# A change to a kernel

A Trainium2 kernel in raw Bass. Each change is traced through the code before it is run; then its result is given, and at the end why.

## The inputs

From the reference program:

~~~python
D_MODEL = 1024
BATCH = 1
SEQ = 256
DEPTH = 2
DEC_BATCH = 8
DEC_SEQ = 1
PAST_LEN = 2048
PAGE_SIZE = 128
MIX_WIDTH = D_MODEL
HG_WIDTH = 3 * D_MODEL // 8
HG_DK = 64
HG_DV = 64
HG_HEADS = HG_WIDTH // HG_DV
RET_WIDTH = 3 * D_MODEL // 8
RET_DV = 64
RET_HEADS = RET_WIDTH // RET_DV
RET_DK = RET_DV // 2
RET_QK = RET_HEADS * RET_DK
S5_WIDTH = MIX_WIDTH - HG_WIDTH - RET_WIDTH
S5_GROUP = 16
S5_GROUPS = S5_WIDTH // S5_GROUP
S5_STATE = 64
D_FF = 4 * D_MODEL
IN_WIDTH = 4 * HG_WIDTH + 2 * RET_QK + 2 * RET_WIDTH + S5_WIDTH
CHUNK = 16
ROPE_BASE = 10000.0
EPS = 1e-5
ALPHA = (2.0 * DEPTH) ** 0.25
BETA = (8.0 * DEPTH) ** -0.25
kernel_name = "hymba_hgrn2_retnet_s5_deepnorm_step"
~~~

The reference program's inputs, by name, type and shape:

~~~text
x_prompt: float32 [1, 256, 1024]
x_sample: float32 [8, 1, 1024]
state_hgrn: float32 [2, 8, 6, 64, 64]
state_ret: float32 [2, 8, 6, 32, 64]
state_s5_re: float32 [2, 8, 16, 64]
state_s5_im: float32 [2, 8, 16, 64]
w_in: float32 [2, 1024, 2944]
hgrn_lb_logits: float32 [2, 384]
hgrn_norm_w: float32 [2, 64]
ret_norm_w: float32 [2, 384]
s5_log_dt: float32 [2, 16]
s5_a_re: float32 [2, 16, 64]
s5_a_im: float32 [2, 16, 64]
s5_b_re: float32 [2, 16, 64, 16]
s5_b_im: float32 [2, 16, 64, 16]
s5_c_re: float32 [2, 16, 16, 64]
s5_c_im: float32 [2, 16, 16, 64]
s5_d: float32 [2, 256]
s5_glu_w: float32 [2, 256, 256]
s5_glu_b: float32 [2, 256]
w_out: float32 [2, 1024, 1024]
ln1_w: float32 [2, 1024]
ln1_b: float32 [2, 1024]
w_up: float32 [2, 1024, 4096]
w_down: float32 [2, 4096, 1024]
ln2_w: float32 [2, 1024]
ln2_b: float32 [2, 1024]
~~~

## The kernel

This version passes the check below. Parts that the changes do not touch are left out, as marked.

~~~python
from contextlib import ExitStack
import numpy as np
import concourse.bass as bass
from concourse import mybir
ALU = mybir.AluOpType
ACT = mybir.ActivationFunctionType
F32 = mybir.dt.float32
F32R = mybir.dt.float32r
U8 = mybir.dt.uint8
DEPTH = 2
D_MODEL = 1024
SEQ = 256
NSAMP = 8
PAST_LEN = 2048
T = SEQ + NSAMP
KT = D_MODEL // 128
HEADS = 6
DV = 64
HG_FT = HEADS * DV // 128
# ... lines 20 to 26 left out
S5_CHUNKS = SEQ // S5_STEP
# ... lines 28 to 52 left out
    return DOWN_A + KT + FF_HALF + (c - DOWN_B) // 2
N_TILES = tile_index(N_CHUNKS - 1) + 1
PV = {}
_at = 0
for _name, _n in (("log_dt", 8), ("a_re", 8), ("a_im", 8), ("d", 2), ("glu_b", 2), ("hg_norm", 1), ("ret_norm", 3),
                  ("ln1_w", 8), ("ln1_b", 8), ("ln2_w", 8), ("ln2_b", 8), ("logits", 3)):
    PV[_name] = (_at, _n)
    _at += _n
N_PV = _at
CV = {}
_at = 0
for _name, _n in (("ident", 128), ("head_mean", 128), ("model_mean", 128), ("cos", T), ("sin", T),
                  ("decay", HEADS * 256), ("k_decay", 512), ("gamma", 2), ("eps", 1), ("pair_sum", 2), ("quad_sum", 4), ("steps", S5_CHUNKS)):
    CV[_name] = (_at, _n)
    _at += _n
N_CV = _at
MATS = 512 + 512 + 512 + 512
PLAN = [{c: [] for c in range(N_CHUNKS)} for _ in range(DEPTH)]
def _plan(step, *names, layers=range(DEPTH)):
    for layer in layers:
        PLAN[layer][step] += names
# ... lines 74 to 83 left out
_plan(10, *[("s5_tab_in", 0, _t) for _t in range(4)], layers=(0,))
_plan(11, *[("s5_tab_near", 0, _h) for _h in range(2)], layers=(0,))
for _l in range(DEPTH):
    _plan(S5_FROM[_l], ("s5_sel",), layers=(_l,))
    _plan(S5_FROM[_l] + 1, ("s5_in", 0), layers=(_l,))
    _plan(S5_FROM[_l] + 2, ("s5_in", 1), layers=(_l,))
    _plan((14, 5)[_l], ("s5_in_sample",), layers=(_l,))
for _l in range(DEPTH):
    _s = LATER[_l]
    _plan(FIRST_LEVEL[_l] - 1, ("hg_first", 0), ("hg_first", 1), layers=(_l,))
    _plan(FIRST_LEVEL[_l], ("hg_first", 2), layers=(_l,))
    for _r in range(1, 7):
        _plan(8 + _s + _r, *[("hg_level", _r, _h) for _h in range(2)], layers=(_l,))
    _plan(11, ("tr_hi", 0), ("tr_hi", 1), ("tr_hi_sample",), ("tr_hk_sample",), layers=(_l,))
    _plan((14, 5)[_l], ("s5_out", 0), layers=(_l,))
    _plan((15, 6)[_l], ("s5_out", 1), layers=(_l,))
    _plan((15, 7)[_l], ("s5_out_sample",), layers=(_l,))
    for _f in range(3):
        _plan(13 + _s + _f, ("hg_kv", _f), layers=(_l,))
    _plan((18, 10)[_l], ("glu", 0), ("glu", 1), layers=(_l,))
    _plan(15 + _s, ("hg_far", 0), ("hg_far", 1), layers=(_l,))
    _plan(16, ("tr_rk", 0), ("tr_rk", 1), ("ret_score", 0), ("ret_score", 1), layers=(_l,))
    _plan(16 + _s, ("tr_hkd", 0), ("tr_hkd", 1), layers=(_l,))
    _plan(17 + _s, *[("hg_o_sample", _f) for _f in range(3)], layers=(_l,))
# ... lines 108 to 114 stand in the diff
_plan(22, ("ret_mu", 0), ("ret_mu", 1), ("ret_mu", 2))
_plan(22, ("hg_rs", 0), ("hg_rs", 1), ("hg_rs", 2), layers=(0,))
_plan(OUT0, ("ret_var",), ("ret_rs", 0), ("ret_rs", 1), ("ret_rs", 2))
_plan(DOWN_B + 5, ("ln2_shift", 0), ("ln2_shift", 1))
SUMMED = KT - 2
_plan(DOWN_B + 13, ("ln2_mu", "sum"))
_plan(N_CHUNKS - 1, ("ln2_mu", KT - 2), ("ln2_sq", "sum"), ("ln2_sq", KT - 2), ("ln2_mu", KT - 1), ("ln2_sq", KT - 1))
_plan(OUT0 + 2, ("ln1_shift", 0))
_plan(OUT0 + 3, ("ln1_shift", 1))
_plan(OUT0 + 6, ("ln1_sq", 0), ("ln1_sq", 1), ("ln1_mu", 2), ("ln1_sq", 2))
_plan(OUT0 + 7, ("ln1_mu", 3), ("ln1_sq", 3))
BEHIND_SEVEN = 4
_plan(UP_A, *[(_n, _k) for _k in range(4, KT) for _n in ("ln1_mu", "ln1_sq")])
# ... lines 128 to 136 stand in the diff
            **{"ln2_" + _n: lambda u: [u[:1]] if u[1] == "sum" else [] for _n in ("mu", "sq")},
            "hg_first": lambda u: [("hg_level", 0, h) for h in range(2)] if u[1] == 0 else []}
UNIT_ORDER = [(_l, u) for _l in range(DEPTH) for c in range(N_CHUNKS) for u in PLAN[_l][c] for u in UNITS_OF.get(u[0], lambda u: [u])(u)]
UNIT_AT = {u: n for n, u in enumerate(UNIT_ORDER)}
BY_ROW_TILE = ("hg_level", "hg_far", "ret_score")
UNITS_DONE = {}
for _at in UNIT_ORDER:
    if _at[1][0] not in BY_ROW_TILE:
        UNITS_DONE[_at] = len(UNITS_DONE) + 1
MIX_BANKS = 4
UNSPLIT = (tuple(_c for _c in range(OUT0 + 2) if _c != RG + 1), tuple(range(12, OUT0 + 2)))
SPLIT = [_n % N_CHUNKS not in UNSPLIT[_n // N_CHUNKS] for _n in range(DEPTH * N_CHUNKS)]
FIRST_SPLIT = [min(_c for _c in range(N_CHUNKS) if _c not in UNSPLIT[_l]) for _l in range(DEPTH)]
BY_POOL = 3
BLOCK = 32
PACKED_LEVELS = 5
def build(nc, xT, weights, vectors, matrices, constants, level_masks, state_hg, state_rt, state_s5,
          y_out, hg_p_out, rt_p_out, s5_p_out, hg_s_out, rt_s_out, s5_s_out):
    with ExitStack() as ctx:
        def sb(name, shape, dt=F32):
            return ctx.enter_context(nc.sbuf_tensor(name, shape, dt))
        def sem(name):
            return ctx.enter_context(nc.semaphore(name))
        w_raw = sb("w_raw", [128, RAW_SLOTS, CHUNK])
        w_high = sb("w_high", [128, SPLIT_SLOTS, CHUNK], F32R)
        w_low = sb("w_low", [128, SPLIT_SLOTS, CHUNK], F32R)
        a_high = sb("a_high", [128, KT, T], F32R)
        a_low = sb("a_low", [128, KT, T], F32R)
        X1 = sb("X1", [128, KT, T])
        MIX = sb("MIX", [128, KT, T])
        rot = sb("rot", [128, 2, S5_TILES, S5_CHUNKS])
        mag_step = sb("mag_step", [128, S5_TILES, S5_CHUNKS])
        s5_near = sb("s5_near", [128, S5_TILES, 128])
        consts = sb("consts", [128, N_CV])
        masks = sb("masks", [128, PACKED_LEVELS, BLOCK], U8)
        vecs = sb("vecs", [128, DEPTH, N_PV])
        mats = sb("mats", [128, MATS])
        s5x0 = sb("s5x0", [128, DEPTH, 2, S5_TILES, NSAMP])
        Cs = sb("Cs", [128, S5_TILES, 32])
        s5xs = sb("s5xs", [128, 2, S5_TILES, NSAMP])
        s5fin = sb("s5fin", [128, 2, S5_TILES])
        par = sb("par", [128, 20, DEPTH, S5_TILES])
        low = sb("low", [128, 8, HG_FT])
        st_p = sb("st_p", [128, 5, DV])
        S_hg = sb("S_hg", [128, HG_FT, NSAMP, DV])
        S_rt = sb("S_rt", [128, 2, NSAMP, DV])
# ... lines 183 to 189 stand in the diff
                def msb(name, shape, dt=F32):
                    return mixers.enter_context(nc.sbuf_tensor(name, shape, dt))
                scratch = msb("scratch", [128, 8448])
                Kg = msb("Kg", [128, HG_FT, T])
                Qg = msb("Qg", [128, HG_FT, T])
# ... lines 195 to 210 left out
        def flat(a, b):
            return scratch[:, a:b]
# ... lines 213 to 220 left out
        P1, P2, P3 = flat(0, 512), flat(512, 1024), flat(1024, 1536)
        U_step = flat(1536, 2048).rearrange("p (q s k) -> p q s k", q=4, s=2)
        s5_end = flat(2048, 3072).rearrange("p (r j k) -> p r j k", r=2, j=S5_TILES)
        s5tmp = flat(0, 256).rearrange("p (i r j t) -> p i r j t", i=2, r=2, j=S5_TILES)
        U_wide = flat(8192, 8256).rearrange("p (h q t) -> p h q t", h=2, q=4)
        kt_hg = flat(0, 768).rearrange("p (a b) -> p a b", a=2)
        far = flat(768, 1536).rearrange("p (a b c) -> p a b c", a=2, b=3)
        kt_rt = flat(3072, 3584).rearrange("p (a b) -> p a b", a=2)
        qs_rt = flat(2048, 3072).rearrange("p (a b v) -> p a b v", a=2, b=NSAMP)
        qdec = [flat(3072 + 1536 * i, 3840 + 1536 * i).rearrange("p (a b) -> p a b", a=3) for i in range(2)]
        kdec = [flat(3840 + 1536 * i, 4608 + 1536 * i).rearrange("p (a b) -> p a b", a=3) for i in range(2)]
# ... lines 232 to 237 stand in the diff
        Gg = X1[:, 3:6, :].rearrange("p a b -> p (a b)")[:, 0:3 * SEQ].rearrange("p (a b) -> p a b", a=3)
        Vf, Y = MIX[:, 0:6, :], MIX[:, 6:8, :]
        sq0 = flat(KT * T, KT * T + T)
        sq_r = flat(KT * T + T, KT * T + 2 * T)
        ln1_shift, ln1_d, ln1_rs = (late[:, 4874 + T * i:4874 + T * i + T] for i in range(3))
        pre_high = [pre_a[:, k, :] for k in range(KT)]
        pre_low = [pre_a[:, KT, :], pre_a[:, KT + 1, :]] + [pre_x[:, WIDE * i:WIDE * i + WIDE] for i in range(KT - 2)]
        sq = flat(0, KT * T).rearrange("p (a b) -> p a b", a=KT)
        def cv(name):
            a, n = CV[name]
            return consts[:, a:a + n]
# ... lines 249 to 254 left out
        ident = cv("ident")
        decay = cv("decay").rearrange("p (h t) -> p h t", h=HEADS)
        k_decay = cv("k_decay").rearrange("p (a b) -> p a b", a=2)
# ... lines 258 to 263 left out
        s5_pow_in = (by_power(flat(6144, 8192)), by_power(MIX[:, :, :].rearrange("p a b -> p (a b)")[:, 0:2048]))
        tab_tmp = (flat(0, 1536), V_tok[:, :, :, :].rearrange("p a b c -> p (a b c)"))
        turns = (flat(6144, 8192), MIX[:, :, :].rearrange("p a b -> p (a b)")[:, 0:2048])
# ... lines 267 to 279 left out
        unit_done = sem("unit_done")
# ... lines 281 to 304 left out
        hrs_ready = sem("hrs_ready")
        rrs_ready = sem("rrs_ready")
# ... lines 307 to 381 left out
        def wait_unit(eng, l, name):
# ... lines 383 to 389 left out
            else:
                eng.wait_ge(unit_done, UNITS_DONE[l, name])
        def bank(l, name):
            return mix_bank[unit_index(l, name) % MIX_BANKS]
# ... lines 394 to 509 left out
        def _(pe):
            def unit(l, name):
                g = unit_index(l, name)
                need(pe, unit_free[g % MIX_BANKS], g // MIX_BANKS)
                return mix_bank[g % MIX_BANKS]
            def s5_tab_in(l, u):
# ... lines 516 to 522 left out
                mm.then_inc(unit_done, 1)
            def s5_tab_near(l, u):
# ... lines 525 to 534 left out
                mm.then_inc(unit_done, 1)
            def s5_sel(l, u):
# ... lines 537 to 542 left out
                mm.then_inc(unit_done, 1)
            def s5_in(l, u):
# ... lines 545 to 549 left out
                for jj in range(4):
                    for r in range(2):
                        at = 256 * r + 64 * jj
                        mm = pe.matmul(b[:, at:at + 64], tab_in[:, 4 * h + jj, r, :], U_step[:, jj, h, :], start=True, stop=True)
                mm.then_inc(unit_done, 1)
            def s5_in_sample(l, u):
# ... lines 556 to 558 left out
                for r in range(2):
                    for h in range(2):
                        at = 64 * r + 32 * h
                        mm = pe.matmul(b[:, at:at + 32], B_s5[:, h, r, :], U_wide[:, h, :, :].rearrange("p q t -> p (q t)"), start=True, stop=True)
                mm.then_inc(unit_done, 1)
            def s5_out(l, u):
# ... lines 565 to 567 left out
                for s in (u[1],):
                    for t in range(S5_STEP):
# ... lines 570 to 572 left out
                        for r in range(2):
                            for q in range(4):
                                o = y5_bank[32 * q:32 * q + 32, s, 64 * t + 1:64 * t + 64]
                                mm = pe.matmul(o, tab_out[:, r, 4 * s + q, t + 1, :], s5_end[:, r, 4 * s + q, 0:63], start=False, stop=(r == 1),
                                               tile_position=(0, 32 * q))
                if u[1]:
                    mm.then_inc(y5_done, 1)
            def s5_out_sample(l, u):
# ... lines 581 to 587 left out
                mm.then_inc(unit_done, 1)
            def transposes(l, u, src, rows, cols):
# ... lines 590 to 592 left out
                mm.then_inc(unit_done, 1)
# ... lines 594 to 617 left out
            def hg_first(l, u):
# ... lines 619 to 626 left out
                for t in range(2):
                    for i in range(4):
                        block = slice(128 * t + BLOCK * i, 128 * t + BLOCK * i + BLOCK)
                        for h in range(2):
                            rows = slice(64 * h, 64 * h + 64)
# ... lines 632 to 638 left out
            def hg_level(l, u):
# ... lines 640 to 646 left out
                for f in range(3):
                    for t in range(2):
                        for i in range(4 if r < PACKED_LEVELS else 2 if r == 5 else 1):
# ... lines 650 to 652 left out
                            for h in range(2):
                                rows = slice(64 * h, 64 * h + 64)
# ... lines 655 to 669 left out
            def hg_state(l, u):
                pe.wait_ge(kt_ready, 2 * l + 2)
                b = unit(l, u)
                for ft in range(3):
                    for t in range(2):
                        for h in (2 * ft, 2 * ft + 1):
                            mm = pe.matmul(b[64 * (h % 2):64 * (h % 2) + 64, 64 * ft:64 * ft + 64], kt_hg[:, t, 64 * h:64 * h + 64],
                                           V_tok[:, t, 0, 64 * h:64 * h + 64], start=(t == 0), stop=(t == 1), tile_position=(0, 64 * (h % 2)))
                mm.then_inc(unit_done, 1)
            def hg_kv(l, u):
# ... lines 680 to 682 left out
                b = unit(l, u)
                for h in range(2):
                    mm = pe.matmul(b[64 * h:64 * h + 64, :].rearrange("p (b v) -> p b v", b=8), ks_tok[:, 128 * ft + 64 * h:128 * ft + 64 * h + 64],
                                   v_own[V_OWN[ft]][:, :, 64 * h:64 * h + 64], start=True, stop=True, tile_position=(0, 64 * h))
                mm.then_inc(unit_done, 1)
            def ret_kv(l, u):
                i = u[1]
                pe.wait_ge(ks_ready, 2 * l + 2)
                b = unit(l, u)
                for h in range(4 * i, min(4 * i + 4, HEADS)):
                    pe.wait_ge(vown_ready, 6 * l + 3 + h // 2 + 1)
                    o = b[32 * (h % 4):32 * (h % 4) + 32, :].rearrange("p (b v) -> p b v", b=8)
                    mm = pe.matmul(o, kr_tok[:, 32 * h:32 * h + 32], v_own[V_OWN[3 + h // 2]][:, :, 64 * (h % 2):64 * (h % 2) + 64],
                                   start=True, stop=True, tile_position=(0, 32 * (h % 4)))
                    if h in (3, 5):
                        mm.then_inc(unit_done, 1)
            def hg_o(l, u):
# ... lines 700 to 704 left out
                b = unit(l, u)
                halves = [(h, b[64 * h:64 * h + 64, :], slice(128 * ft + 64 * h, 128 * ft + 64 * h + 64)) for h in range(2)]
                for h, o, hc in halves:
                    pe.matmul(o[:, 0:128], V_tok[:, 0, 0, hc], near[:, h, ft, 0, :], start=True, stop=True, tile_position=(0, 64 * h))
                for h, o, hc in halves:
                    pe.matmul(o[:, 128:256], V_tok[:, 0, 0, hc], far[:, h, ft, :], start=True, stop=False, tile_position=(0, 64 * h))
                for h, o, hc in halves:
                    mm = pe.matmul(o[:, 128:256], V_tok[:, 1, 0, hc], near[:, h, ft, 1, :], start=False, stop=True, tile_position=(0, 64 * h))
                mm.then_inc(unit_done, 1)
            def hg_o_sample(l, u):
                pe.wait_ge(qshg_ready, l + 1)
                name, ft = u
                b = bank(l, (name,)) if ft else unit(l, (name,))
                for bp in range(NSAMP // 2):
                    at = 2 * (4 * ft + bp)
                    mm = pe.matmul(b[:, at:at + 2], qs_hg[:, ft, 2 * bp:2 * bp + 2, :].rearrange("p b v -> p (b v)"), cv("pair_sum"), start=True, stop=True)
                if ft == 2:
                    mm.then_inc(unit_done, 1)
            def ret_o_sample(l, u):
                pe.wait_ge(qsrt_ready, l + 1)
                name, i = u
                b = bank(l, (name,)) if i else unit(l, (name,))
                for bp in range(NSAMP // 2):
                    at = 16 * i + 4 * bp
                    mm = pe.matmul(b[:, at:at + 4], qs_rt[:, i, 2 * bp:2 * bp + 2, :].rearrange("p b v -> p (b v)"), cv("quad_sum"), start=True, stop=True)
                if i:
                    mm.then_inc(unit_done, 1)
            def ret_score(l, u):
# ... lines 733 to 735 left out
                pair = [(h, unit(l, ("ret_score", h))) for h in (u[1], u[1] + 1)]
                for h, b in pair:
                    q, i = 32 * (h % 4), h // 4
                    pe.matmul(b[:, 0:256], KR[q:q + 32, i, 0:128], QR[q:q + 32, i, 0:256], start=True, stop=True, tile_position=(q, 0))
                for h, b in pair:
                    q, i = 32 * (h % 4), h // 4
                    pe.matmul(b[:, 256:384], KR[q:q + 32, i, 128:256], QR[q:q + 32, i, 128:256], start=True, stop=True,
                              tile_position=(q, 0)).then_inc(score_done[h % 2], 1)
            def ret_state(l, u):
                pe.wait_ge(ktr_ready, 2 * l + 2)
                pe.wait_ge(vtok_ready, 4 * l + 4)
                b = unit(l, u)
                for heads in ((0, 1, 2, 3), (4, 5)):
                    for t in range(2):
                        for h in heads:
                            q, i = 32 * (h % 4), h // 4
                            mm = pe.matmul(b[q:q + 32, 64 * i:64 * i + 64], kt_rt[:, t, 32 * h:32 * h + 32], V_tok[:, t, 1, 64 * h:64 * h + 64],
                                           start=(t == 0), stop=(t == 1), tile_position=(0, q))
                mm.then_inc(unit_done, 1)
            def ret_o(l, u):
# ... lines 756 to 758 left out
                b = unit(l, u)
                halves = [(h, 64 * (h % 2), b[64 * (h % 2):64 * (h % 2) + 64, :], slice(64 * h, 64 * h + 64)) for h in (2 * ft, 2 * ft + 1)]
                for h, at, o, hc in halves:
                    pe.matmul(o[:, 0:128], V_tok[:, 0, 1, hc], RS[:, h, 0:128], start=True, stop=True, tile_position=(0, at))
                for h, at, o, hc in halves:
                    pe.matmul(o[:, 128:256], V_tok[:, 0, 1, hc], RS[:, h, 128:256], start=True, stop=False, tile_position=(0, at))
                for h, at, o, hc in halves:
                    mm = pe.matmul(o[:, 128:256], V_tok[:, 1, 1, hc], RS[:, h, 256:384], start=False, stop=True, tile_position=(0, at))
                mm.then_inc(unit_done, 1)
            def glu(l, u):
                pe.wait_ge(gelu_done, l + 1)
                b = unit(l, u)
                for k in range(2):
                    mm = pe.matmul(b[:, 0:T], glu_w[:, k, 128 * u[1]:128 * u[1] + 128], Y[:, k, :], start=(k == 0), stop=(k == 1))
                mm.then_inc(unit_done, 1)
# ... lines 774 to 809 stand in the diff
                b = unit(l, (name,)) if k == first else bank(l, (name,))
                pe.wait_ge(ready, n)
                mm = pe.matmul(b[:, 0:T], cv("model_mean"), src[:, k, :], start=(k == first), stop=(k == last))
                if k == last:
                    mm.then_inc(unit_done, 1)
            def ln1_shift_(l, u):
# ... lines 816 to 822 left out
            def summed_mean(l, u, sum_ready, tile_sum, ready, src):
                name, k = u
                if k == "sum":
                    b = unit(l, (name,))
                    pe.wait_ge(sum_ready, l + 1)
                    pe.matmul(b[:, 0:T], cv("model_mean"), tile_sum, start=True, stop=False)
                    return
                pe.wait_ge(ready, 8 * l + k + 1)
                mm = pe.matmul(bank(l, (name,))[:, 0:T], cv("model_mean"), src[:, k, :], start=False, stop=(k == KT - 1))
                if k == KT - 1:
                    mm.then_inc(unit_done, 1)
# ... lines 834 to 837 left out
            units = dict(s5_tab_in=s5_tab_in, s5_tab_near=s5_tab_near, s5_sel=s5_sel, s5_in=s5_in, s5_in_sample=s5_in_sample, s5_out=s5_out, s5_out_sample=s5_out_sample, tr_hi=tr_hi, tr_hi_sample=tr_hi_sample,
                         tr_rv=tr_rv, tr_rv_sample=tr_rv_sample, tr_hk_sample=tr_hk_sample, tr_rk_sample=tr_rk_sample, tr_rk=tr_rk, tr_hkd=tr_hkd,
                         hg_first=hg_first, hg_level=hg_level, hg_far=hg_far, hg_state=hg_state, hg_kv=hg_kv, ret_kv=ret_kv, hg_o=hg_o, hg_o_sample=hg_o_sample,
                         ret_o_sample=ret_o_sample, ret_score=ret_score, ret_state=ret_state, ret_o=ret_o, glu=glu, hg_ms=hg_ms, ret_mu=ret_mu,
# ... lines 842 to 929 left out
        def _(act):
            def tile(l, c):
                return dense_tile(act, l, c)
# ... lines 933 to 935 left out
            def copied(s, n, freed):
                act.wait_ge(s, n)
                act.sem_inc(freed, 1)
# ... lines 939 to 953 left out
            def table_copies(l, lx, part):
# ... lines 955 to 959 left out
                else:
                    for h in range(2):
                        b, fu = got(l, ("s5_tab_near", lx, h))
                        bv = b[:, :].rearrange("p (j n) -> p j n", j=4)
                        for i in range(S5_STEP):
                            rows = slice(32 * i, 32 * i + 32)
                            act.activation(s5_near[rows, 4 * h:4 * h + 4, 32 * i:128], bv[rows, :, 32 * i:128], ACT.Copy).then_inc(tab_ready, 1)
                        copied(tab_ready, 12 * lx + 4 * h + 8, fu)
            def near_top(l, r):
                n = 32 if r == 5 else 64
                for h in range(2):
                    b, fu = got(l, ("hg_level", r, h))
                    bv = b[:, 0:6 * n].rearrange("p (f t c) -> p f t c", f=HG_FT, t=2)
                    for at in (0, 64) if r == 5 else (0,):
                        act.activation(near[at:at + n, h, :, :, at + n:at + 2 * n], bv[at:at + n, :, :, :], ACT.Copy).then_inc(near_top_ready, 1)
                    copied(near_top_ready, 10 * l + (2 * h + 2 if r == 5 else 9 + h), fu)
            def near_unpack(l):
                act.wait_ge(near_ready, 10 * l + 10)
                for i in range(4):
                    rows = slice(BLOCK * i, BLOCK * i + BLOCK)
                    act.activation(near[rows, :, :, :, BLOCK * i:BLOCK * i + BLOCK],
                                   near_packed[rows, :, :, :].rearrange("p h (f t) c -> p h f t c", t=2), ACT.Copy).then_inc(near_top_ready, 1)
# ... lines 982 to 984 left out
            def mixer_work(l, c):
                if HF < c <= HF + 3:
# ... lines 987 to 990 left out
                    act.activation(sig_n[:, i, :], p, ACT.Sigmoid, scale=-1.0).then_inc(sig_ready, 1)
                    copied(sig_ready, 6 * l + 2 * i + 2, fr)
                    act.wait_ge(bounds_ready, 1)
                    act.activation(Fg[:, i, :], sig_f[:, i, 0:SEQ], ACT.Identity, scale=one_lb, bias=lb).then_inc(gate_ready, 1)
                    act.activation(Fs[:, i, :], sig_f[:, i, SEQ:T], ACT.Identity, scale=one_lb, bias=lb).then_inc(gate_ready, 1)
                    act.activation(Kg[:, i, :], sig_n[:, i, :], ACT.Copy, scale=one_lb).then_inc(gate_ready, 1)
# ... lines 997 to 1014 left out
                elif c == RQ + 2:
                    p, fr = tile(l, RQ + 1)
                    act.activation(QR[0:64, 1, :], p[0:64], ACT.Copy).then_inc(rqk_ready, 1)
                    act.activation(KR[0:64, 1, :], p[64:128], ACT.Copy, scale=RET_DK ** -0.5).then_inc(rqk_ready, 1)
                    copied(rqk_ready, 4 * l + 3, fr)
                elif c == RQ + 3:
                    p, fr = tile(l, RQ + 2)
                    act.activation(KR[:, 0, :], p, ACT.Copy, scale=RET_DK ** -0.5).then_inc(rqk_ready, 1)
# ... lines 1023 to 1065 left out
                if c == (17, 9)[l]:
                    act.wait_ge(gelarg_ready, l + 1)
                    act.activation(gel, gel, ACT.Sigmoid, scale=GELU_C1).then_inc(gel_ready, 1)
                if c == (19, 11)[l]:
                    for m in range(2):
                        b, fu = got(l, ("glu", m))
                        act.activation(gel[:, m, :], b[:, 0:T], ACT.Sigmoid, bias=pv(l, "glu_b")[:, m:m + 1]).then_inc(gel_ready, 1)
# ... lines 1073 to 1083 left out
                if c == 18 + s:
# ... lines 1085 to 1091 left out
                    for ft in range(3):
                        b, fu = got(l, ("hg_o", ft))
                        act.activation(MIX[:, ft, 0:SEQ], b[:, 0:SEQ], ACT.Copy).then_inc(ohg_copied, 1)
                        copied(ohg_copied, 7 * l + 4 + ft + 1, fu)
                        act.activation(head_sq[:, ft, :], MIX[:, ft, :], ACT.Square).then_inc(hsq_ready, 1)
# ... lines 1097 to 1101 left out
                    copied(stp_ready, 3 * l + 1, fu)
                if c == 19:
                    b, fu = got(l, ("tr_rv_sample",))
                    act.activation(vs_tok[:, 1, :], b[0:NSAMP, 0:384], ACT.Copy).then_inc(vs_ready, 1)
                    copied(vs_ready, 2 * l + 2, fu)
                    b, fu = got(l, ("tr_rk_sample",))
                    act.activation(kr_tok, b[0:NSAMP, 0:256], ACT.Copy).then_inc(ks_ready, 1)
                    copied(ks_ready, 2 * l + 2, fu)
                    for t in range(2):
                        b, fu = got(l, ("tr_rv", t))
                        act.activation(V_tok[:, t, 1, :], b[:, 0:384], ACT.Copy).then_inc(vtok_ready, 1)
                        copied(vtok_ready, 4 * l + 2 + t + 1, fu)
                if c == 21:
                    for ft in range(3):
                        b, fu = got(l, ("ret_o", ft))
                        act.activation(MIX[:, 3 + ft, 0:SEQ], b[:, 0:SEQ], ACT.Copy).then_inc(ort_copied, 1)
                        copied(ort_copied, 11 * l + ft + 1, fu)
# ... lines 1119 to 1121 left out
                    copied(stp_ready, 3 * l + 3, fu)
                if c == 22:
                    b, fu = got(l, ("ret_o_sample",))
# ... lines 1125 to 1131 left out
                    copied(ort_copied, 11 * l + 11, fu)
                if c == 20 + s:
                    head_root(l, ("hg_ms",), 0, hsd_ready)
                if c == 23:
                    for ft in range(3):
                        act.wait_ge(orc_ready, 3 * l + ft + 1)
# ... lines 1138 to 1146 stand in the diff
            def mixer_end(l):
                act.wait_ge(chunk_done, l * N_CHUNKS + N_IN)
                for i in (0, 1, 2):
                    split_a(l, i, hmix_ready, 3 * l + i + 1)
                for i in (6, 7):
# ... lines 1152 to 1156 left out
            def ln1_columns(l):
                at, _ = PV["ln1_w"]
                act.activation(pre_a[:, 0:KT, T:WIDE].rearrange("p k j -> p j k"), vecs[:, l, at:at + 2 * KT].rearrange("p (j k) -> p j k", j=2), ACT.Copy).then_inc(columns_ready, 1)
            def ln1_scaled(l, m):
                act.wait_ge(xc_ready, 8 * l + m + 1)
                act.activation(pre_high[m][:, 0:T], X1[:, m, :], ACT.Copy, scale=pv(l, "ln1_w")[:, m:m + 1]).then_inc(prehigh_ready, 1)
            def ln1_square(l, m):
                act.activation(sq[:, m, :], X1[:, m, :], ACT.Square).then_inc(xsq_ready, 1)
            def ln1_mean(l):
# ... lines 1166 to 1168 left out
                copied(mean_ready, 2 * l + 2, fu)
            def ln1_deviation(l):
                act.wait_ge(var_ready, l + 1)
                act.activation(sq0, sq_r, ACT.Sqrt, bias=cv("eps")).then_inc(deviation_ready, 1)
            def ln1_step(l, c):
                if c == OUT0 + 4:
                    b, fu = got(l, ("ln1_shift",))
                    act.activation(ln1_shift, b[:, 0:T], ACT.Copy, scale=float(KT / 2)).then_inc(shift_ready, 1)
                    copied(shift_ready, l + 1, fu)
                    ln1_columns(l)
                for at, tiles in ((OUT0 + 5, (0, 1, 2)), (OUT0 + 6, (3, 4)), (OUT0 + 7, (5, 6)), (OUT0 + 7, (7,))):
                    if c == at:
# ... lines 1181 to 1186 left out
            def ln1_output(l, m):
                act.wait_ge(xn_ready, 8 * l + m + 1)
                act.activation(X1[:, m, :], X1[:, m, :], ACT.Identity, bias=pv(l, "ln1_b")[:, m:m + 1]).then_inc(x1_ready, 1)
# ... lines 1190 to 1194 left out
            def ln2_step(l, c):
                k = c - DOWN_B
                if k == 6:
                    b, fu = got(l, ("ln2_shift",))
                    act.activation(ln1_shift, b[:, 0:T], ACT.Copy, scale=float(KT / 2)).then_inc(shift2_ready, 1)
# ... lines 1200 to 1205 left out
            def norm(l):
# ... lines 1207 to 1212 left out
                act.activation(sq0, sq_r, ACT.Sqrt, bias=cv("eps")).then_inc(deviation2_ready, 1)
                for m in range(KT):
                    act.wait_ge(scaled2_ready, 8 * l + m + 1)
                    to, done = (a_high, ahigh_ready) if l + 1 < DEPTH else (X, y_ready)
                    act.activation(to[:, m, :], X[:, m, :], ACT.Identity, bias=pv(l, "ln2_b")[:, m:m + 1]).then_inc(done, 1)
            def ln2_output(l, m):
                act.wait_ge(a_ready, 24 * (l + 1) + m + 1)
                act.activation(X[:, m, :], X[:, m, :], ACT.Identity, bias=pv(l, "ln2_b")[:, m:m + 1]).then_inc(x2_ready, 1)
# ... lines 1221 to 1224 left out
            def linear_hidden(l, m):
                n = 16 * l + m
                act.wait_ge(linear_ready, n + 1)
                act.activation(relu[:, m % 2, :], relu[:, m % 2, :], ACT.Relu, scale=-1.0, bias=row_sums[:, m % 2, 1:2]).then_inc(linear_relu, 1)
# ... lines 1229 to 1302 left out
        def _(dve):
            last = {"sem": None, "n": 0}
            count = {}
            def put(ins, s=None):
                s = dve_step if s is None else s
                count[s.name] = count.get(s.name, 0) + 1
                ins.then_inc(s, 1)
                last["sem"], last["n"] = s, count[s.name]
# ... lines 1311 to 1321 left out
            def tile(l, c):
                return dense_tile(dve, l, c)
            tt, ts, stt, cp = dve.tensor_tensor, dve.tensor_scalar, dve.scalar_tensor_tensor, dve.tensor_copy
# ... lines 1325 to 1380 left out
            def s5_tables(l):
# ... lines 1382 to 1414 left out
                both, one = [128, 2, 8, 32], [128, 8, 32]
# ... lines 1416 to 1454 left out
            def s5_half(l, h):
# ... lines 1456 to 1468 left out
                for r in range(2):
                    at = slice(256 * r, 256 * r + 256)
# ... lines 1471 to 1567 left out
            def rotary(l, X_):
# ... lines 1569 to 1571 left out
                put(tt(X_[:, :, :], X_[:, :, :], cv("cos").unsqueeze(1).broadcast_to([128, 2, T]), ALU.mult))
                chain(tt(sw, sw, cv("sin").unsqueeze(1).broadcast_to([128, 2, T]), ALU.mult))
# ... lines 1574 to 1580 left out
            def hgrn_sample_decay(l):
                dve.wait_ge(states_loaded, 32 * (l + 1))
                S = S_hg[:, :, :, :].rearrange("p a b v -> p (a b) v")
                put(tt(S, S, Fs[:, :, :].rearrange("p a b -> p (a b)").unsqueeze(2).broadcast_to([128, 24, DV]), ALU.mult))
# ... lines 1585 to 1590 left out
            def hgrn_sample_q(l):
                settle()
                for ft in range(3):
                    put(tt(qs_hg[:, ft, :, :], S_hg[:, ft, :, :], Qg[:, ft, SEQ:T].unsqueeze(2).broadcast_to([128, NSAMP, DV]), ALU.mult),
                        qshg_ready if ft == 2 else None)
            def ret_sample_add(l, i):
# ... lines 1597 to 1599 left out
                put(stt(S, S, cv("gamma")[0:n, i:i + 1], b[0:n, :], ALU.mult, ALU.add), srt_ready)
                free(fu)
            def ret_sample_q(l):
                settle()
                for i in range(2):
                    put(tt(qs_rt[:, i, :, :], S_rt[:, i, :, :], QR[:, i, SEQ:T].unsqueeze(2).broadcast_to([128, NSAMP, DV]), ALU.mult),
                        qsrt_ready if i == 1 else None)
            def ret_scores(l, h):
                b, fu = got(l, ("ret_score", h))
                put(tt(RS[:, h, 0:256], b[:, 0:256], decay[:, h, :], ALU.mult))
                put(tt(RS[:, h, 256:384], b[:, 256:384], decay[:, h, 0:128], ALU.mult), rs_ready)
                free(fu)
            def ret_k_decay(l, t):
                b, fu = got(l, ("tr_rk", t))
# ... lines 1614 to 1622 stand in the diff
                    b, fu = got(l, (name, ft))
                    put(tt(MIX[:, 3 * w + ft, :], MIX[:, 3 * w + ft, :], b[:, 0:T], ALU.mult), ready)
                    free(fu)
            def mixer_work(l, c):
                if c in (S5_FROM[l] + 2, S5_FROM[l] + 3):
# ... lines 1628 to 1719 left out
            def columns_low(l, ks):
                at, _ = PV["ln1_w"]
# ... lines 1722 to 1913 left out
def _pack_weights(w_in, w_out, w_up, w_down):
    a = 384
    seg = {"hq": 0, "hf": a, "hi": 2 * a, "hg": 3 * a, "rq": 4 * a, "rk": 4 * a + 192, "rv": 4 * a + 384, "rg": 5 * a + 384, "su": 6 * a + 384}
    def cut(name, n, at=0):
        return w_in[:, :, seg[name] + at:seg[name] + at + n]
# ... lines 1919 to 1926 left out
    return np.ascontiguousarray(np.concatenate(out, axis=1))
def _columns(x, tiles):
    return x.reshape(DEPTH, tiles, 128).transpose(2, 0, 1)
def _constants():
    c = np.zeros((128, N_CV), np.float32)
    def put(name, value):
        a, n = CV[name]
        c[:, a:a + n] = value
    put("ident", np.eye(128))
    put("head_mean", np.kron(np.eye(2), np.ones((64, 64))) / 64)
# ... lines 1937 to 1944 left out
    log_gamma = np.log1p(-np.exp2(-5.0 - np.arange(HEADS))).astype(np.float32).astype(np.float64)
    s, t = np.arange(128)[:, None], np.arange(256)[None, :]
    dec = np.where(t >= s, np.exp(log_gamma[:, None, None] * np.maximum(t - s, 0)), 0.0)
    put("decay", dec.transpose(1, 0, 2).reshape(128, -1))
    left = 255 - np.arange(256)
    kd = np.zeros((2, 128, 256))
    kd[:, :, :192] = np.exp(left[:, None] * np.repeat(log_gamma, RET_DK)[None, :]).reshape(2, 128, 192)
    put("k_decay", kd.transpose(1, 0, 2).reshape(128, 512))
    g = np.zeros((128, 2))
    g[:, 0] = np.repeat(np.exp(log_gamma[:4]), 32)
    g[:64, 1] = np.repeat(np.exp(log_gamma[4:]), 32)
    put("gamma", g)
    put("eps", EPS)
    put("steps", S5_STEP * np.arange(S5_CHUNKS))
    put("pair_sum", np.kron(np.eye(2), np.ones((64, 1))))
    put("quad_sum", np.kron(np.eye(4), np.ones((32, 1))))
    masks = np.zeros((128, PACKED_LEVELS, BLOCK), np.uint8)
    s, t = np.arange(128)[:, None] % BLOCK, np.arange(BLOCK)[None, :]
    masks[:, 0, :] = (s >> 1 == t >> 1) & (s <= t)
    for L in range(1, PACKED_LEVELS):
        masks[:, L, :] = (s >> (L + 1) == t >> (L + 1)) & ((s >> L) & 1 == 0) & ((t >> L) & 1 == 1)
    return c, masks
def kernel(**inputs):
# ... lines 1968 to 1976 left out
    def put(name, value):
        at, n = PV[name]
        vec[:, :, at:at + n] = value
# ... lines 1980 to 1994 left out
    for g in range(16):
        s, j, o = g // 8, g // 2, g % 2
        for r, n in enumerate(("re", "im")):
# ... lines 1998 to 2006 left out
    arrays["state_hg"] = np.ascontiguousarray(a["state_hgrn"].reshape(DEPTH, NSAMP, 3, 128, DV).transpose(0, 3, 2, 1, 4))
# ... lines 2008 to 2027 left out
    return tuple(np.ascontiguousarray(v) for v in (
        y[:SEQ].reshape(1, SEQ, D_MODEL), y[SEQ:].reshape(NSAMP, 1, D_MODEL),
        hg_p, rt_p, s5_p[0], s5_p[1], hg_s, rt_s, s5_s[0], s5_s[1]))
~~~

## The check

Each version is built for the chip and then run in the instruction-level simulator with its race detector on. The run must end, and the outputs must be finite and agree with the reference within bounds. A version can fail by a data race, a semaphore race, a deadlock, NaN or inf, wrong values, a read of memory that it has not written, or a refusal by the build. The simulator fills memory that was never written with NaN and refuses most reads of bytes that still belong to an earlier tile.

## Change 1, to the kernel above

~~~diff
--- before.py
+++ after.py
@@ -108,7 +108,7 @@
     _plan(17, ("ret_score", 2), ("ret_score", 3), layers=(_l,))
     _plan(17 + _s, ("hg_o", 0), ("hg_o", 1), ("hg_o", 2), ("hg_state",), layers=(_l,))
     _plan(18, ("tr_rv_sample",), ("tr_rk_sample",), ("tr_rv", 0), ("tr_rv", 1), ("ret_score", 4), ("ret_score", 5), layers=(_l,))
-    _plan((22, 19)[_l], *[("hg_ms", _t) for _t in range(3)], layers=(_l,))
+    _plan((22, 19)[_l], ("hg_ms",), layers=(_l,))
 _plan(20, ("ret_kv", 0), ("ret_kv", 1), ("ret_o", 0), ("ret_o", 1), ("ret_o", 2), ("ret_state",))
 _plan(21, ("ret_o_sample", 0), ("ret_o_sample", 1))
 _plan(21, ("hg_rs", 0), ("hg_rs", 1), ("hg_rs", 2), layers=(1,))
@@ -128,9 +128,9 @@
 for _l in range(DEPTH - 1):
     _plan(TABLES_AT, *[("s5_tab_in", _l + 1, _t) for _t in range(4)], layers=(_l,))
     _plan(TABLES_AT + 1, *[("s5_tab_near", _l + 1, _h) for _h in range(2)], layers=(_l,))
-STOPS = ({19: (3, 6), 21: (4,), 22: (3, 6)}, {17: (3, 6), 19: (3, 6), 21: (4,)})
+STOPS = ({19: (3, 6), 21: (4,), 22: (2,)}, {17: (3, 6), 21: (4,)})
 UNITS_OF = {"s5_out": lambda u: [],
-            **{_n: lambda u: [u[:1]] if u[1] == 0 else [] for _n in ("hg_o_sample", "ret_o_sample", "hg_ms")},
+            **{_n: lambda u: [u[:1]] if u[1] == 0 else [] for _n in ("hg_o_sample", "ret_o_sample")},
             **{_n + "_shift": lambda u: [u[:1]] if u[1] == 0 else [] for _n in ("ln1", "ln2")},
             "ln1_mu": lambda u: [u[:1]] if u[1] == 2 else [],
             "ln1_sq": lambda u: [u[:1]] if u[1] == 0 else [],
@@ -183,7 +183,6 @@
         near = sb("near", [128, 2, HG_FT, 2, 128])
         near_packed = sb("near_packed", [128, 2, 2 * HG_FT, BLOCK])
         V_tok = sb("V_tok", [128, 2, 2, 384])
-        head_sd = sb("head_sd", [128, 2, 3, HEADS])
         with ExitStack() as residual_stream:
             X = residual_stream.enter_context(nc.sbuf_tensor("X", [128, KT, T], F32))
             with ExitStack() as mixers:
@@ -232,6 +231,7 @@
         level_space = flat(3072, 6144)
         qs_hg = flat(1536, 3072).rearrange("p (a b v) -> p a b v", a=3, b=NSAMP)
         RS = flat(6144, 8448).rearrange("p (a b) -> p a b", a=HEADS)
+        head_sd = flat(0, 2 * T).rearrange("p (a b) -> p a b", a=2)
         head_sq = flat(4608, 4608 + 6 * T).rearrange("p (a b) -> p a b", a=6)
         swapped = X1[:, 0:2, :]
         sig_f, sig_n, gel = X1[:, 0:3, :], X1[:, 3:6, :], X1[:, 6:8, :]
@@ -774,36 +774,33 @@
             def head_mean(l, u, src):
                 b = unit(l, u)
                 pe.matmul(b[:, 0:T], cv("head_mean"), src, start=True, stop=True).then_inc(unit_done, 1)
-            def head_power(b, w, ts):
-                for t in ts:
-                    n = (128, 128, NSAMP)[t]
-                    for ft in range(3):
-                        mm = pe.matmul(b[0:n, 6 * t + 2 * ft:6 * t + 2 * ft + 2], head_sq[:, 3 * w + ft, 128 * t:128 * t + n], cv("pair_sum"), start=True, stop=True)
-                if ts[-1] == 2:
-                    mm.then_inc(unit_done, 1)
+            def head_power(l, u, w):
+                b = unit(l, u)
+                for ft in range(3):
+                    rows = slice(BLOCK * ft, BLOCK * ft + BLOCK)
+                    mm = pe.matmul(b[rows, 0:T], cv("pair_sum").unsqueeze(1).broadcast_to([128, BLOCK // 2, 2]), head_sq[:, 3 * w + ft, :],
+                                   start=True, stop=True, tile_position=(0, BLOCK * ft))
+                mm.then_inc(unit_done, 1)
             def head_spread(l, u, w):
+                ft = u[1]
                 b = unit(l, u)
-                for t, n in enumerate((128, 128, NSAMP)):
-                    for h in range(2):
-                        one = 2 * u[1] + h
-                        mm = pe.matmul(b[64 * h:64 * h + 64, 128 * t:128 * t + n], head_sd[0:n, w, t, one:one + 1].broadcast_to([n, 64]), ident[0:n, 0:n],
-                                       start=True, stop=True, tile_position=(0, 64 * h))
-                mm.then_inc(unit_done, 1)
+                rows = slice(BLOCK * ft, BLOCK * ft + BLOCK)
+                pick = ident[rows, BLOCK * ft:BLOCK * ft + 2].unsqueeze(2).broadcast_to([BLOCK, 2, DV])
+                pe.matmul(b[:, 0:T], pick, head_sd[rows, w, :], start=True, stop=True, tile_position=(BLOCK * ft, 0)).then_inc(unit_done, 1)
             def hg_ms(l, u):
                 pe.wait_ge(hsq_ready, 3 * l + 3)
-                name, t = u
-                head_power(bank(l, (name,)) if t else unit(l, (name,)), 0, (t,))
+                head_power(l, u, 0)
             def hg_rs(l, u):
-                pe.wait_ge(hrs_ready, 2 * l + 2)
+                pe.wait_ge(hrs_ready, l + 1)
                 head_spread(l, u, 0)
             def ret_mu(l, u):
                 pe.wait_ge(ort_copied, 11 * l + 11)
                 head_mean(l, u, MIX[:, 3 + u[1], :])
             def ret_var(l, u):
                 pe.wait_ge(rsq_ready, 3 * l + 3)
-                head_power(unit(l, u), 1, range(3))
+                head_power(l, u, 1)
             def ret_rs(l, u):
-                pe.wait_ge(rrs_ready, 2 * l + 2)
+                pe.wait_ge(rrs_ready, l + 1)
                 head_spread(l, u, 1)
             def partial_mean(l, u, ready, n, src, first, last):
                 name, k = u
@@ -1138,9 +1135,8 @@
                         act.activation(head_sq[:, 3 + ft, :], MIX[:, 3 + ft, :], ACT.Square).then_inc(rsq_ready, 1)
             def head_root(l, name, w, ready):
                 b, fu = got(l, name)
-                act.activation(head_sd[:, w, 0:2, :], b[:, 0:12].rearrange("p (t h) -> p t h", t=2), ACT.Sqrt, scale=1.0 / 64, bias=cv("eps")).then_inc(ready, 1)
-                act.activation(head_sd[0:NSAMP, w, 2, :], b[0:NSAMP, 12:18], ACT.Sqrt, scale=1.0 / 64, bias=cv("eps")[0:NSAMP]).then_inc(ready, 1)
-                copied(ready, 2 * l + 2, fu)
+                act.activation(head_sd[0:96, w, :], b[0:96, 0:T], ACT.Sqrt, scale=1.0 / 64, bias=cv("eps")[0:96]).then_inc(ready, 1)
+                copied(ready, l + 1, fu)
             def split_a(l, m, ready, n):
                 act.wait_ge(ready, n)
                 act.activation(a_high[:, m, :], MIX[:, m, :], ACT.Copy).then_inc(ahigh_ready, 1)
@@ -1614,9 +1610,8 @@
                 put(tt(kt_rt[:, t, :], b[:, 0:256], k_decay[:, t, :], ALU.mult), ktr_ready)
                 free(fu)
             def head_inverse(l, w, sd, ready):
-                dve.wait_ge(sd, 2 * l + 2)
-                put(dve.reciprocal(head_sd[:, w, 0:2, :], head_sd[:, w, 0:2, :]), ready)
-                put(dve.reciprocal(head_sd[0:NSAMP, w, 2, :], head_sd[0:NSAMP, w, 2, :]), ready)
+                dve.wait_ge(sd, l + 1)
+                put(dve.reciprocal(head_sd[0:96, w, :], head_sd[0:96, w, :]), ready)
             def head_scale(l, name, w, ready):
                 settle()
                 for ft in range(3):
~~~

### Trace

1. The hunks, in order.
   - `_plan`: `hg_ms` becomes one entry instead of three parts.
   - `STOPS`: split points change for steps 19 and 22. `UNITS_OF` drops `hg_ms`.
   - `head_sd`: its own [128,2,3,6] buffer is removed. It becomes `flat(0, 2 * T)`, scratch columns 0..527, as [128,2,264].
   - `head_power`: three matmuls, 32 output rows each, 264 columns, column tiles 0, 32, 64.
   - `head_spread`: one matmul per unit, K=32, row tile `(BLOCK * ft, 0)`, incrementing `unit_done`.
   - Waits on `hrs_ready` and `rrs_ready` go from `2 * l + 2` to `l + 1`.
   - `head_root`: one ACT write to `head_sd[0:96, w, :]` and one increment. `head_inverse`: one DVE reciprocal and one increment.

2. Unit numbering. Before, `UNITS_OF` mapped part 0 of `hg_ms` to `("hg_ms",)` and parts 1 and 2 to nothing, so one unit per layer. Now the default `[u]` gives `("hg_ms",)`, again one. `unit_index`, bank and `UNITS_DONE` keep their places. `head_power` increments `unit_done` once, on ft=2. `head_root(l, ("hg_ms",), 0, hsd_ready)` uses the same name. The count holds.

3. Semaphore counts. `head_root` increments `ready` once per layer: 1 after layer 0, 2 after layer 1. `copied(ready, l + 1, fu)` and `dve.wait_ge(sd, l + 1)` ask for 1, then 2. `head_inverse` puts once on `ready`, and the two spread waits ask for `l + 1`. All agree.

4. Values of `head_power`. `pair_sum` is [128,2], repeated to [128,16,2], so stationary column 2i+h sums head h of the tile. For ft=1 it writes rows 32..63, row 32+2i+h. All rows 0..95 are written over 264 columns, so `b[0:96, 0:T]` has no unwritten byte. The output is 264 fp32 columns, 1056 of the bank's 2048 bytes. Do the three tiles clear each other's bits? Each is a complete start/stop matmul in its own quadrant, and the Trainium skill's PSUM page makes the clear per bank and per quadrant. It does not hurt.

5. Values of `head_spread`. For ft=2, `rows` is 64..95 and `pick[k, h, v]` is 1 only where k equals h. Output row 64h+v receives `head_sd[64+h, w, :]`, which is head h of tile 2. The remaining 30 rows enter with weight zero and hold finite repeats. The scale 1/64, eps and reciprocal are unchanged. The numbers are right, and both operands start at the same partition as the row tile.

6. Scratch reuse, earlier side. Columns 0..527 lie inside `kt_hg = flat(0, 768)`. `hg_state` reads it at step 17+s, before `hg_ms` at 22 (layer 0) or 19 (layer 1). ACT passes `got` only after the `hg_ms` increment, and TensorE matmuls complete in program order. So `kt_hg` is read out before `head_root` writes. `P1` and `s5tmp` overlap too, but `kt_hg` was written over them first and PE waited for that, so those uses are behind it. `far` starts at 768 and is disjoint. The owners on the left-out lines cannot be checked.

7. Scratch reuse, later side. `sq = flat(0, KT * T)` overwrites the region. `ln1_square` needs X1 after the output projection, whose MIX tiles 3..5 are scaled from `ret_rs`. The scaling waits for that unit, so the spread's read of `head_sd` is finished. In-place use is also ordered: ACT writes, DVE waits `sd`, PE waits `ready`. No reader precedes the writer.

8. Operands. ACT and DVE accesses of 96 partitions start at 0. DVE works in SBUF alone. The zero-step stationary stays inside its partition rows: `pick` keeps dim 0 at one row and 128 columns. No build fault appears. The buffer's removal only frees space.

9. Deadlock in step 22 of layer 0: list order is `hg_ms`, three `ret_mu`, three `hg_rs`. `ret_mu` needs `ort_copied` from ACT's c == 22, whose printed input is step 21's `ret_o_sample`. `hg_rs` then needs `head_root`, which needs only `hg_ms`, already issued. The printed lines form no cycle. The effect of `STOPS` is on left-out lines.

10. Completion of the spread units. Is one counter sound for them? The old spread used row position 0 throughout, with column positions 0 and 64. The new units 0, 1, 2 occupy row tiles 0, 32, 64, disjoint and able to overlap. All three do `.then_inc(unit_done, 1)`. `head_scale` takes unit ft through `got`; the wait for a unit outside the row-tile names is `eng.wait_ge(unit_done, UNITS_DONE[l, name])`, say n, n+1, n+2.

11. The kernel separates such units elsewhere: `BY_ROW_TILE = ("hg_level", "hg_far", "ret_score")` are excluded from `UNITS_DONE`, and `ret_score` increments `score_done[h % 2]`, one semaphore for each of two neighbouring row tiles. `hg_rs` and `ret_rs` are not in that tuple. Does anything order the three? Each waits for the same `hrs_ready` or `rrs_ready` value, already met by the first. `unit_free` concerns four different banks and does not order ft=0 before ft=1. In `_plan(OUT0, ("ret_var",), ("ret_rs", 0), ("ret_rs", 1), ("ret_rs", 2))` they are neighbours.

12. Against this, the Trainium skill's TensorE page reports that tiled matmuls were observed to complete in issue order. On that reading unit_done is ordered on silicon. The check's detector may be stricter: the kernel's own separation by row tile would be needless otherwise. If row tiles are unordered, the wait for n can be met by unit n+1's increment. The banks differ, so no PSUM bank collision precedes it.

13. Weighing. Counts, values, scratch lifetimes and operands close. The remaining exposure is `unit_done` incremented from three disjoint row tiles without the separate counters used by every other printed neighbouring row-tile pair. The forecast is a semaphore race at `hg_rs` or `ret_rs`, with real uncertainty because completion in issue order would let it pass.

Verdict before the run: it fails with a semaphore race (chance of passing: 42 in 100).

### Result

The version was refused by the build.

~~~text
AssertionError: matmul: the stationary operand (lhsT) lowers to [[3033, 128], [0, 16], [1, 2]], which must be a [K, M] pattern with exactly one free dimension (got 3 dims including the partition dim); slice or rearrange lhsT so its free dims merge (the compiler back end: "RHS AP can only have one free dimension")
  line 509, in build: @block.tensor
  line 919, in _: units[u[0]](l, u)
  line 792, in hg_ms: head_power(l, u, 0)
  line 781, in head_power: mm = pe.matmul(b[rows, 0:T], cv("pair_sum").unsqueeze(1).broadcast_to([128, BLOCK // 2, 2]), head_sq[:, 3 * w + ft, :],
~~~

## Trying a fix

The message rejects the stationary operand of `head_power`: 3033 is the row of `consts`, and `[0, 16], [1, 2]` are the free dimensions that `unsqueeze` and `broadcast_to` give `pair_sum`. Steps 0 and 1 cannot merge, and only one free dimension is allowed. The change's `pick` in `head_spread` has the same slip: `[1, 2], [0, 64]`. The repair needs one free dimension in both, with every row of 0..95 written. Columns 48..79 of `head_mean` are 16 of head 0 and 16 of head 1, each 1/64, so `head_root` must lose its scale. Head h then starts at row 32ft+16h. One broadcast `ident` column per half spreads it. Reading rows 0..95 keeps both matmuls on row tile 0, which also removes step 10's concern. No constant or space is added.

~~~diff
--- before.py
+++ after.py
@@ -779,5 +779,5 @@
                 for ft in range(3):
                     rows = slice(BLOCK * ft, BLOCK * ft + BLOCK)
-                    mm = pe.matmul(b[rows, 0:T], cv("pair_sum").unsqueeze(1).broadcast_to([128, BLOCK // 2, 2]), head_sq[:, 3 * w + ft, :],
+                    mm = pe.matmul(b[rows, 0:T], cv("head_mean")[:, 48:80], head_sq[:, 3 * w + ft, :],
                                    start=True, stop=True, tile_position=(0, BLOCK * ft))
                 mm.then_inc(unit_done, 1)
@@ -785,7 +785,9 @@
                 ft = u[1]
                 b = unit(l, u)
-                rows = slice(BLOCK * ft, BLOCK * ft + BLOCK)
-                pick = ident[rows, BLOCK * ft:BLOCK * ft + 2].unsqueeze(2).broadcast_to([BLOCK, 2, DV])
-                pe.matmul(b[:, 0:T], pick, head_sd[rows, w, :], start=True, stop=True, tile_position=(BLOCK * ft, 0)).then_inc(unit_done, 1)
+                for h in range(2):
+                    one = BLOCK * ft + 16 * h
+                    mm = pe.matmul(b[64 * h:64 * h + 64, 0:T], ident[0:96, one:one + 1].broadcast_to([96, 64]), head_sd[0:96, w, :],
+                                   start=True, stop=True, tile_position=(0, 64 * h))
+                mm.then_inc(unit_done, 1)
             def hg_ms(l, u):
                 pe.wait_ge(hsq_ready, 3 * l + 3)
@@ -1136,5 +1138,5 @@
             def head_root(l, name, w, ready):
                 b, fu = got(l, name)
-                act.activation(head_sd[0:96, w, :], b[0:96, 0:T], ACT.Sqrt, scale=1.0 / 64, bias=cv("eps")[0:96]).then_inc(ready, 1)
+                act.activation(head_sd[0:96, w, :], b[0:96, 0:T], ACT.Sqrt, bias=cv("eps")[0:96]).then_inc(ready, 1)
                 copied(ready, l + 1, fu)
             def split_a(l, m, ready, n):
~~~

Both stationary operands now have one free dimension: a contiguous slice, and a broadcast column as the old spread used. Rows 0..95 are still written, the mean carries 1/64 once, and each unit still increments once, from row tile 0. New risks are a contraction of 96 rows beside a 64-column tile, and what the build refusal hid: the new life of `head_sd` in scratch against left-out users, and the changed `STOPS`. These leave a moderate chance of passing. Chance of passing: 71 in 100.

The patched version passed the check.

The pass confirms that operands with one free dimension get past the build, and that the values, the scratch place of `head_sd` and the new `STOPS` meet the check; no run tested any of these hunks alone. The patched version was not run on a chip. The patch cures the fault and mends `head_spread` too. It gives up part of the change: the spread's 32-row contraction on its own row tile and its single matmul per unit.

## Why change 1 failed

The deciding rule comes from the message: the stationary operand must be a [K, M] pattern "with exactly one free dimension". Before the change, `pair_sum` was the moving operand of `head_power`, and the stationary one was a plain slice of `head_sq`. The old spread broadcast the single column `one:one + 1`, which leaves one free dimension of step 0. The build stopped in `head_power`, so the refused version never reached `pick`.

On a chip. The build refuses this version, so no program exists and nothing reaches a chip.

The trace in hindsight. Step 8 went wrong: "The zero-step stationary stays inside its partition rows: `pick` keeps dim 0 at one row and 128 columns. No build fault appears." It tested the partition dimension and the column total and did not write out the free dimensions. It also passed over `pair_sum`, whose operand step 4 had counted only as values. The printed code hinted at the limit: the removed `head_spread` broadcast one column to `[n, 64]`, and no printed stationary operand of the passing kernel lowers to two free dimensions.

Steps 10 to 13 forecast a race on `unit_done` from row tiles 0, 32 and 64. The build's refusal came first, and the patched version keeps every spread matmul on row tile 0, so its pass neither confirms nor refutes that race. Reading the detector's rule from the kernel's own separation by row tile was an inference, not a finding.

To carry over. When a change gives a matmul a new stationary operand, broadcast or not, write out its [step, count] list and see that all free dimensions merge into one; a step-0 dimension beside a step-1 dimension, both with counts above 1, does not.
